# A change to a kernel

A Trainium2 kernel in Tile. Each change is traced through the code before it is run; then its result is given, and at the end why.

## The inputs

From the reference program:

~~~python
D_MODEL = 1024
BATCH = 1
SEQ = 256
DEPTH = 2
CHUNK = 64
D_A = 512
CONV_A_WIDTH = 31
D_B = 512
POOL_WINDOWS = (2, 4, 8, 16)
POOL_GROUPS = len(POOL_WINDOWS)
POOL_GROUP_DIM = D_B // POOL_GROUPS
D_MIX_EVEN = D_A + D_B
IN_EVEN = 2 * D_A + D_B
D_C = 512
CONV_C_WIDTH = 3
D_D = 512
SGU_BLOCK = 128
SGU_HEADS = 4
SGU_HEAD_DIM = D_D // SGU_HEADS
D_MIX_ODD = D_C + D_D
IN_ODD = 3 * D_C + 2 * D_D
D_FF_DENSE = 2816
N_EXPERTS = 8
TOP_K = 2
D_FF_EXPERT = 3584
ALPHA = (2 * DEPTH) ** 0.25
BETA = (8 * DEPTH) ** -0.25
LN_EPS = 1e-5
N_EVEN = (DEPTH + 1) // 2
N_ODD = DEPTH // 2
kernel_name = "hybrid_conv_pool_shortconv_sgu_moe_deepnorm"
~~~

The reference program's inputs, by name, type and shape:

~~~text
x: float32 [1, 256, 1024]
even_w_in: float32 [1, 1024, 1536]
even_conv_a_w: float32 [1, 31, 512]
even_conv_a_b: float32 [1, 512]
even_norm_a_g: float32 [1, 512]
even_norm_a_b: float32 [1, 512]
even_pool_w: float32 [1, 4, 128, 128]
even_pool_scale: float32 [1, 512]
even_w_out: float32 [1, 1024, 1024]
even_ln1_g: float32 [1, 1024]
even_ln1_b: float32 [1, 1024]
even_ffn_w_gate: float32 [1, 1024, 2816]
even_ffn_w_up: float32 [1, 1024, 2816]
even_ffn_w_down: float32 [1, 2816, 1024]
even_ln2_g: float32 [1, 1024]
even_ln2_b: float32 [1, 1024]
odd_w_in: float32 [1, 1024, 2560]
odd_conv_c_w: float32 [1, 3, 512]
odd_sgu_norm_g: float32 [1, 512]
odd_sgu_norm_b: float32 [1, 512]
odd_sgu_w: float32 [1, 4, 128, 128]
odd_sgu_b: float32 [1, 4, 128]
odd_w_out: float32 [1, 1024, 1024]
odd_ln1_g: float32 [1, 1024]
odd_ln1_b: float32 [1, 1024]
odd_router: float32 [1, 1024, 8]
odd_moe_w_gate: float32 [1, 8, 1024, 3584]
odd_moe_w_up: float32 [1, 8, 1024, 3584]
odd_moe_w_down: float32 [1, 8, 3584, 1024]
odd_ln2_g: float32 [1, 1024]
odd_ln2_b: float32 [1, 1024]
~~~

## The kernel

This version passes the check below. Parts that the changes do not touch are left out, as marked.

~~~python
from collections import deque
from contextlib import ExitStack
import concourse.bass as bass
import concourse.tile as tile
from concourse import mybir
from concourse._compat import with_exitstack
F32 = mybir.dt.float32
F32R = mybir.dt.float32r
I32 = mybir.dt.int32
U32 = mybir.dt.uint32
AF = mybir.ActivationFunctionType
OP = mybir.AluOpType
AX = mybir.AxisListType
PSUM = bass.MemoryType.PSUM
P = 128
T = 256
D = 1024
DB = D // P
FF = 2816
FE = 3584
# ... lines 21 to 23 left out
WIN_TAPS = 31
E_TAPS = 6
LNS = ("even_ln1", "even_ln2", "odd_ln1")
RSQRT_SEED = 0x5F3759DF
HI_BUFS, LO_BUFS = 6, 5
LOOK_HI, LOOK_LO = 4, 3
# ... lines 30 to 42 stand in the diff
HOLD_EARLY, HOLD_FF = 1, 9
CUT_FF, CUT_GATE = 3, 6
FIRST_CUT = 1
WARM = (6, 0, 0)
FAST1, HI1, LO1 = True, 5, 4
# ... lines 48 to 54 stand in the diff
    def __getitem__(self, at):
        p, k, f = at
        if isinstance(k, int):
            return self.tiles[k // 4][p, k % 4, f]
        q = k.start // 4
        return self.tiles[q][p, k.start - 4 * q:k.stop - 4 * q, f]
@with_exitstack
def tile_trunk(ctx: ExitStack, tc: tile.TileContext, a: dict, out: bass.AP, caps=CAPS, starts=STARTS,
               stop=None, dump=None):
    nc = tc.nc
    te, ve, se, pe_, sy = nc.tensor, nc.vector, nc.scalar, nc.gpsimd, nc.sync
    ctx.enter_context(tc.manual_schedule())
    consts = ctx.enter_context(tc.tile_pool(name="consts", bufs=1))
    rawp = ctx.enter_context(tc.tile_pool(name="rawp", bufs=RAW_BUFS))
    hip = ctx.enter_context(tc.tile_pool(name="hip", bufs=HI_BUFS))
    lop = ctx.enter_context(tc.tile_pool(name="lop", bufs=LO_BUFS))
    tok = ctx.enter_context(tc.tile_pool(name="tok", bufs=1))
    small = ctx.enter_context(tc.tile_pool(name="small", bufs=4))
    early = ExitStack()
    fx = ctx.enter_context(tc.tile_pool(name="fx", bufs=1, side="right"))
    big = early.enter_context(tc.tile_pool(name="big", bufs=1))
    lnp = early.enter_context(tc.tile_pool(name="lnp", bufs=1))
    psum = ctx.enter_context(tc.tile_pool(name="psum", bufs=4, space=PSUM))
    def bank(tag="mm"):
        return psum.tile([P, 512], F32, name=tag, tag=tag)
    def mm(o, lhsT, rhs, start, stop):
        te.matmul(o, lhsT, rhs, start=start, stop=stop)
# ... lines 82 to 84 left out
    def cols_chunk(w, c0):
        chunks.append((lambda: w[:, c0:c0 + 256].rearrange("(k p) f -> p k f", p=P), DB, 256))
    def rows_chunk(w, r0):
        chunks.append((lambda: w[r0:r0 + 256, :].rearrange("(k p) f -> p k f", p=P), 2, D))
    def block_chunk(w, r0, c0):
        chunks.append((lambda: w[r0:r0 + 512, c0:c0 + 512].rearrange("(k p) f -> p k f", p=P), 4, 512))
    def raw_half(n):
        c, h = divmod(n, 2)
        src, k, f = chunks[c]
        if c in ahead and ahead[c] in ("whi", "wlo"):
            if c not in raws:
                pool = hip if ahead[c] == "whi" else lop
                raws[c] = [pool.tile([P, k // 2, f], F32, name=ahead[c]) for _ in range(2)]
                for i, r in enumerate(raws[c]):
                    sy.dma_start(r, src()[:, i * k // 2:(i + 1) * k // 2, :])
            return raws[c][h]
        if c not in raws:
            tag = ahead.get(c, "raw")
            raws[c] = slot_pools[tag[:2]].tile([P, k, f], F32, name="raw", tag=tag)
# ... lines 104 to 107 left out
            elif c < len(chunks) - LAST_CUT:
# ... lines 109 to 112 left out
        return raws[c][:, :, h * P:(h + 1) * P] if k == DB else raws[c][:, h * k // 2:(h + 1) * k // 2, :]
# ... lines 114 to 116 left out
    def prep(hi_to, lo_to):
        hi_to, lo_to = (min(v, 2 * len(chunks) - 1) for v in (hi_to, lo_to))
        while made["hi"] <= hi_to:
# ... lines 120 to 122 left out
            if n not in his and n not in plain:
                his[n] = hip.tile(list(r.shape), F32R, name="whi")
                se.activation(his[n], r, AF.Copy)
        while made["lo"] <= lo_to:
            n = made["lo"]
            made["lo"] += 1
            if n not in los and n not in plain:
                r = raw_half(n)
                los[n] = lop.tile(list(r.shape), F32R, name="wlo")
                ve.tensor_tensor(los[n], r, his[n].bitcast(F32), op=OP.subtract)
    def spare_half():
        if not spare:
            two = rawp.tile([P, 2, D], F32R, name="held", tag="raw")
            spare.extend((two[:, 0, :], two[:, 1, :]))
        return spare.pop(0)
    def hold(n):
        r = raw_half(n)
        for d in (his, los):
            if n not in d:
                d[n] = spare_half().rearrange("p (k f) -> p k f", k=r.shape[1])
                if d is his:
                    se.activation(his[n], r, AF.Copy)
# ... lines 145 to 161 left out
    fg, fu, fd = a["even_ffn_w_gate"][0], a["even_ffn_w_up"][0], a["even_ffn_w_down"][0]
    o_in, o_out = a["odd_w_in"][0], a["odd_w_out"][0]
    mg, mu, md = a["odd_moe_w_gate"][0], a["odd_moe_w_up"][0], a["odd_moe_w_down"][0]
# ... lines 165 to 174 left out
    for i in range(NFP):
        cols_chunk(fg, i * 256)
        cols_chunk(fu, i * 256)
        if 0 < i < NFP - 1:
            rows_chunk(fd, (i - 1) * 256)
    for i in (NFP - 2, NFP - 1):
        rows_chunk(fd, i * 256)
    n_odd = 2 * len(chunks)
    for r0 in (0, 512):
        block_chunk(o_in, r0, 2048)
    for c0 in (1536, 1792, 1024, 1280, 512, 768, 0, 256):
        cols_chunk(o_in, c0)
# ... lines 187 to 193 stand in the diff
        if c in IN_HI + IN_LO:
            continue
        tag = min((v[0], t) for t, v in held_by.items() if t == "raw" or AHEAD[t][0] <= c < AHEAD[t][1])[1]
        held_by[tag] = held_by[tag][1:] + [c]
        if tag != "raw":
            ahead[n_moe // 2 + c] = tag
    passes = [[(p, n - n0) for p, n0 in starts if 0 <= n - n0 < NFB] for n in range(max(n0 for _, n0 in starts) + NFB)]
    plan = []
    for n, g in enumerate(passes):
        gate = [("g", p, f) for p, f in g]
        up = [("u", p, f) for p, f in g]
        dn = [("d", p, f) for p, f in passes[n - 1]] if n else []
        plan += gate + (dn + up if len(g) > 1 else up + dn)
    plan += [("d", p, f) for p, f in passes[-1]]
    last = starts[-1][0]
    spills, kept = {}, []
    for p, n0 in starts:
        kept = [(m, k) for m, k in kept if m + NFB > n0]
        spills[p] = []
        for _, n in _blocks(caps[p]):
            k = 2 if n == P else 1
            spills[p].append(sum(v for _, v in kept) + k > 4)
            if not spills[p][-1]:
                kept.append((n0, k))
    if len(passes[-1]) == 1 and caps[last] < P:
        plan.insert(len(plan) - 2, plan.pop(len(plan) - 5))
    def expert(p, w, r0, nr, c0, ncol):
        def src():
            if p and p not in eid_reg:
                eid_reg[p] = sy.value_load(ctli[0:1, p:p + 1], min_val=0, max_val=NE - 1)
            if p == 0:
                v = w[0, r0:r0 + nr, c0:c0 + ncol]
            else:
                v = w[bass.ds(eid_reg[p], 1), r0:r0 + nr, c0:c0 + ncol].rearrange("o r f -> (o r) f")
# ... lines 228 to 240 stand in the diff
    def stay_warm(n, w, m=None):
        m = w[:, 0:512] if m is None else m
        b = bank("acc") if n else None
        for _ in range(n):
            mm(b[:, :m.shape[1]], w[:, 0:P], m, True, True)
    ev = ctx.enter_context(ExitStack())
    evp = ev.enter_context(tc.tile_pool(name="evp", bufs=1))
# ... lines 248 to 255 left out
    X = tok.tile([P, 2, D], F32, name="tok")
# ... lines 257 to 277 left out
    def vec(n, j):
        i = 4 * names.index(n) + j
        return vecs[:, i:i + 1]
    def load_vecs():
        b = bank()
        te.transpose(b[:, 0:28], vrow, ident[:28, :28])
        te.transpose(b[:, 128:252], crow, ident[:124, :124])
        se.activation(vecs, b[:, 0:28], AF.Copy)
        se.activation(convw, b[:, 128:252], AF.Copy)
    def load_gains():
        b = bank("acc")
        te.transpose(b[:, 0:48], lrow, ident[:48, :48])
        se.activation(lnv, b[:, 0:48], AF.Copy)
    def split_T(src, dst, t):
        for q in range(2):
            b = bank()
# ... lines 294 to 296 left out
            split(dst[:, 4 * q:4 * q + 4, t * P:(t + 1) * P], dst[:, 4 * q:4 * q + 4, T + t * P:T + (t + 1) * P],
                  b3)
    def gained_T(dst, t, q, ln):
        bs = [bank("acc" if t else "mm") for _ in range(2)]
        for k in range(4):
            c = 4 * q + k
            o = bs[k // 2][:, k % 2 * P:(k % 2 + 1) * P]
            if t in quick:
                mm(o, X[:, t, c * P:(c + 1) * P], quick[t][0], True, True)
            else:
                te.transpose(o, X[:, t, c * P:(c + 1) * P], ident)
        for k in range(4):
            c = 4 * q + k
            o = bs[k // 2][:, k % 2 * P:(k % 2 + 1) * P]
# ... lines 311 to 315 left out
    def turn_split(dst, ln):
        cs = {}
        def turn(t, q, part):
            h = dst[:, 4 * q:4 * q + 4, t * P:(t + 1) * P]
            if part == 0:
                cs[t, q] = evac[0][:, 512 * q:512 * (q + 1)].rearrange("p (k f) -> p k f", k=4)
                gained_T(cs[t, q], t, q, ln)
                se.activation(h, cs[t, q], AF.Copy)
# ... lines 324 to 327 left out
    def ws_tile(w, xT, b=None, t=None):
        wh, wl = w
        if b is None:
            b = bank()
        o, ol = b, b[:, :T]
        if t is not None:
            o = ol = b.rearrange("p (s u f) -> p s u f", s=2, u=2)[:, :, t, :]
        for k in range(DB):
            x_, xl = xT[:, k, :], xT[:, k, :T]
            if t is not None:
                x_ = xl = x_.rearrange("p (s u f) -> p s u f", s=2, u=2)[:, :, t, :]
            if k < DB - 1:
                mm(o, wh[:, k, :], x_, k == 0, False)
                mm(ol, wl[:, k, :], xl, False, False)
            else:
                mm(ol, wl[:, k, :], xl, False, False)
                mm(o, wh[:, k, :], x_, False, True)
        return b
    evac = []
    def combine(b, o=None):
        c = evac[0][:, 1024 + T * (evac[1] % 2):][:, 0:T]
        se.activation(c, b[:, T:], AF.Copy)
        if o is None:
            o = evac[0][:, T * (evac[1] % 4):][:, 0:T]
        evac[1] += 1
        ve.tensor_tensor(o, b[:, :T], c, op=OP.add)
        return o
    def wm(o, lh, ll, wh, wl, start, stop):
        mm(o, lh, wh, start, False)
        mm(o, ll, wh, False, False)
        mm(o, lh, wl, False, stop)
    def split(dst_hi, dst_lo, y, scale=None):
        if scale is None:
            se.activation(dst_hi, y, AF.Copy)
            ve.tensor_tensor(dst_lo, y, dst_hi.bitcast(F32), op=OP.subtract)
        else:
            se.activation(dst_hi, y, AF.Copy, scale=scale)
            ve.scalar_tensor_tensor(dst_lo, y, scale, dst_hi.bitcast(F32), op0=OP.mult, op1=OP.subtract)
    def rstd_of(v):
        n = v.shape[1]
        def new(name):
            return small.tile([P, n], F32, name=f"{name}{n}", bufs=4 if n == 1 else 2)
        def times(y, h):
            u = new("ln_u")
# ... lines 372 to 377 left out
        e, y = new("ln_v"), new("ln_y")
        ve.tensor_scalar(e, v, EPS, None, op0=OP.add)
        ve.tensor_scalar(y.bitcast(I32), e.bitcast(I32), -0.5, float(RSQRT_SEED), op0=OP.mult, op1=OP.add)
        h = [new("ln_h") for _ in range(2)]
        for a_, f in zip(h, (-0.5, -1.6875)):
            ve.tensor_scalar(a_, e, f, None, op0=OP.mult)
        u, t, z, r = times(y, h[0]), new("ln_t"), new("ln_z"), new("ln_y")
        ve.scalar_tensor_tensor(t, u, 5.0 / 3.0, u, op0=OP.add, op1=OP.mult)
        ve.scalar_tensor_tensor(z, t, 1.25, y, op0=OP.add, op1=OP.mult)
# ... lines 387 to 393 stand in the diff
        return slice(h * 512, (h + 1) * 512)
    def stats(parts):
        st = small.tile([P, len(parts), 6], F32, name="ln_st")
        for i, s in enumerate(parts):
            ve.bn_stats(st[:, i, :], s)
        return aggregate(st)
    def residual(xres, acc, t, h, st):
        s = slice(h * 512, (h + 1) * 512)
        ve.scalar_tensor_tensor(xres[:, t, s], xres[:, t, s], ALPHA, acc, op0=OP.mult, op1=OP.add)
        ve.bn_stats(st[:, h, :], xres[:, t, s])
    quick = {}
    def unit(t, st, fast):
# ... lines 406 to 412 stand in the diff
                s = slice(h * 512, (h + 1) * 512)
                se.activation(r[:, s], r[:, s], AF.Identity, bias=off)
            rs = rstd_of(mv[:, 1:2])
            diag = lnp.tile([P, P], F32, name="rstds", bufs=2)
            ve.tensor_scalar(diag, ident, rs, None, op0=OP.mult)
            quick[t] = diag, rs
            return
        rs = rstd_of(mv[:, 1:2])
        ve.tensor_scalar(off, mv[:, 0:1], rs, -1.0, op0=OP.mult, op1=OP.mult)
        for h in range(2):
            s = slice(h * 512, (h + 1) * 512)
            se.activation(r[:, s], r[:, s], AF.Identity, scale=rs, bias=off)
    def level(t):
        if t in quick:
            for h in range(2):
                r = X[:, t, half(h)]
                se.activation(r, r, AF.Copy, scale=quick[t][1])
    def affine(gb, t, h):
        r = X[:, t, half(h)]
        ve.tensor_tensor(r, r, gb[0][:, half(h)], op=OP.mult)
        ve.tensor_tensor(r, r, gb[1][:, half(h)], op=OP.add)
    def gains(which, rows):
        for i, w in enumerate(("_g", "_b")):
            pe_.dma_start(rows[:, i, :], bcast(a[which + w][0], D))
        return rows[:, 0, :], rows[:, 1, :]
    def residual_ln(acc, lhs, ws, which, turn, nxt, more, last=False):
        sts = [small.tile([P, 2, 6], F32, name="ln_st") for _ in range(2)]
        left = [[(h, i) for h in range(2) for i in range(len(ws))] for _ in range(2)]
        if which == "even_ln1":
            left[0].sort(key=lambda o: (o[1] > 1, o[1] if o[1] < 2 else 0))
        def rows(t, upto):
            while left[t] and len(left[t]) > 2 * len(ws) - upto:
                h, i = left[t].pop(0)
                s = half(h)
                lh, ll = lhs(i, t)
                wm(acc[t][h], lh, ll, ws[i][0][:, 0, s], ws[i][1][:, 0, s], False, i == len(ws) - 1)
        rows(0, 8)
        rows(1, 8 if last else TURN_AT[0])
        for h in range(2):
            residual(X, acc[0][h], 0, h, sts[0])
        unit(0, sts[0], not last)
        residual(X, acc[1][0], 1, 0, sts[1])
        if last:
            residual(X, acc[1][1], 1, 1, sts[1])
        turn(0, 0, 0)
        rows(1, TURN_AT[1])
        turn(0, 1, 0)
        rows(1, 8)
        turn(0, 0, 1)
        if not last:
            residual(X, acc[1][1], 1, 1, sts[1])
        turn(0, 1, 1)
        at = state["use"]
        prep(state["use"] + (more if last or not FAST1 else HI1), made["lo"] - 1)
        unit(1, sts[1], FAST1 and not last)
        prep(state["use"] + more, state["use"] + (0 if last else more - 1 if not FAST1 else LO1))
        if last:
            stay_warm(WAIT[0], ws[-1][0][:, 0, :])
        nxt(0, 0)
        if last:
# ... lines 473 to 476 left out
        if not last:
            prep(at + more, at + more - 1)
# ... lines 479 to 485 left out
    def out_proj(yT, hook=None, plain_y=None):
        acc = [[bank("acc") for _ in range(2)] for _ in range(2)]
        ks = (4, 5, 6, 7, 0, 1, 2, 3)
# ... lines 489 to 555 left out
        for _ in range(min(n, len(bg))):
# ... lines 557 to 559 left out
    held = [fx.tile([P, n, P], F32, name="diag", tag=tag) for n, tag in ((16, "ft"), (4 * E_TAPS - 16, "fd"))]
# ... lines 561 to 583 left out
    for pair in range(2):
# ... lines 585 to 599 left out
    bs = [bank("acc") for _ in range(2)]
# ... lines 601 to 618 left out
    bs = [bank("acc") for _ in range(2)]
# ... lines 620 to 626 left out
    bs = [bank("acc") for _ in range(2)]
# ... lines 628 to 639 left out
    def conv_norm(i):
# ... lines 641 to 644 left out
        bs = []
# ... lines 646 to 649 left out
        mv = small.tile([P, 2, 2], F32, name="ln_mv2", bufs=1)
# ... lines 651 to 708 left out
        ve.tensor_tensor(s, s, sg, op=OP.mult)
# ... lines 710 to 719 left out
    acc, lhs, ws = out_proj(yT, hook, yb if PLAIN_Y else None)
    ev.close()
    fe = ctx.enter_context(tc.tile_pool(name="fe", bufs=1, side="right"))
    evac.append(fe.tile([P, 2048], F32, name="evac", tag="fe"))
# ... lines 724 to 732 left out
    acc = [[bank("acc") for _ in range(2)] for _ in range(2)]
# ... lines 734 to 751 left out
    fy = ctx.enter_context(tc.tile_pool(name="fy", bufs=1, side="right"))
    slot_pools.update(ra=rawp, f0=fx, f1=fx, fd=fx, ft=fx, fe=fe, fa=fy, fb=fy, fc=fy)
    fa = fy.tile([P, 2, 1024], F32, name="fa")
    fb = fy.tile([P, 2 * 1024 + 4], F32, name="fb")
    fc = fy.tile([P, 4, 512], F32, name="fc")
# ... lines 757 to 779 left out
    def gate_norm(t):
        mv = stats([vd[:, t, :]])
# ... lines 782 to 796 left out
    for pair in range(2):
# ... lines 798 to 804 left out
    for pair in range(2):
# ... lines 806 to 813 left out
        ve.tensor_tensor(s, b, sbs, op=OP.add)
# ... lines 815 to 820 left out
    for pair in range(2):
# ... lines 822 to 832 left out
    for pair in range(2):
# ... lines 834 to 856 left out
    slots = {}
    for base, n in {(b0, n0) for c in caps for b0, n0 in _blocks(c)}:
        t_ = consts.tile([P, P], F32, name=f"slot{base}_{n}")
        pe_.iota(t_.rearrange("p (a s) -> p a s", s=n), pattern=[[0, P // n], [1, n]], base=base + 1,
                 channel_multiplier=0, allow_small_or_imprecise_dtypes=True)
        slots[base, n] = t_
    def cst(shape, name, dt=F32):
        return consts.tile(shape, dt, name=name)
    m8, idx, idf = cst([P, 2, NE], "m8"), cst([P, 2, NE], "idx", U32), cst([P, 2, NE], "idf")
    xrT = []
    def logits_T(t, q, part):
        if part == 0:
            if not xrT:
                two = big.tile([P, 2, DB, P], F32, name="xrt", tag="big")
                xrT.extend(two[:, i] for i in range(2))
            gained_T(xrT[t][:, 4 * q:4 * q + 4, :], t, q, "odd_ln1")
    def logits(t, part):
        if part:
            return
        b = bank()
        for k in range(DB):
            mm(b[:, :NE], xrT[t][:, k, :], rt[:, k, :], k == 0, k == DB - 1)
# ... lines 879 to 881 left out
    acc, lhs, ws = out_proj(yT)
    gb = gains("odd_ln1", fx.tile([P, 2, D], F32, name="rows", tag="fd"))
    residual_ln(acc, lhs, ws, "odd_ln1", logits_T, logits, 4, True)
# ... lines 885 to 891 left out
    ve.tensor_tensor(sel, e1, e2, op=OP.add)
# ... lines 893 to 895 left out
    se.activation(warm, sm[:, 1, 0:1], AF.Silu)
    b = bank()
    mm(b[:, 0:8], upper, sel[:, 0, :], True, True)
    mm(b[:, 8:16], upper, sel[:, 1, :], True, False)
    mm(b[:, 8:16], ones, sel[:, 0, :], False, True)
    bc = bank()
    mm(bc[:, 0:8], ones, sel[:, 0, :], True, False)
    mm(bc[:, 0:8], ones, sel[:, 1, :], False, True)
    stay_warm(WAIT[3], ws[-1][0][:, 0, :])
    s1, cnt = vals[:, 0:2, :], vals[:, 5, :]
    ve.scalar_tensor_tensor(s1, b[:, 0:16].rearrange("p (t e) -> p t e", t=2), 1.0, sel, op0=OP.add,
                            op1=OP.mult)
    gates = vals[:, 2:4, :]
    def gating():
        ve.tensor_scalar(sm[:, 2, :], sm[:, 1, :], 1.0, None, op0=OP.add)
        ve.reciprocal(sm[:, 2, :], sm[:, 2, :])
        ve.tensor_tensor(sm[:, 3, :], sm[:, 1, :], sm[:, 2, :], op=OP.mult)
        ve.tensor_tensor(e1, e1, sm[:, 2, :, None].to_broadcast([P, 2, NE]), op=OP.mult)
        ve.tensor_tensor(e2, e2, sm[:, 3, :, None].to_broadcast([P, 2, NE]), op=OP.mult)
        ve.tensor_tensor(gates, e1, e2, op=OP.add)
# ... lines 916 to 933 stand in the diff
    s1P, gateP = valsP[:, 0:2, :], valsP[:, 2:4, :]
    oh = cst([P, NE, NE], "oh")
    sq = [P, NE, NE]
    ctli = cst([P, NE + 1], "ctli", I32)
    def ranking():
        key, rank = cst([P, NE], "key"), cst([P, NE], "rank")
        ve.scalar_tensor_tensor(key, cnt, 8.0, keyofs, op0=OP.mult, op1=OP.add)
        c = mop.tile([P, 6, NE, NE], F32, name="bypos", tag="mh", bufs=2)
        ve.tensor_tensor(c[:, 0], key[:, None, :].to_broadcast(sq), key[:, :, None].to_broadcast(sq), op=OP.is_gt)
        ve.tensor_reduce(rank, c[:, 0], axis=AX.X, op=OP.add)
        ve.tensor_tensor(oh, iota_p, rank[:, None, :].to_broadcast(sq), op=OP.is_equal)
        ve.tensor_tensor(c, oh[:, None, :, :].to_broadcast([P, 6, NE, NE]),
                         vals[:, :, None, :].to_broadcast([P, 6, NE, NE]), op=OP.mult)
        ve.tensor_reduce(valsP, c, axis=AX.X, op=OP.add)
        ve.tensor_tensor(key, valsP[:, 5, :], capt, op=OP.is_gt)
        ve.tensor_copy(ctli[:, 0:NE], valsP[:, 4, :])
        ve.tensor_reduce(ctli[:, NE:NE + 1], key, axis=AX.X, op=OP.max)
    blocks = [_blocks(c) for c in caps]
    Xg, Sg = {}, {}
    many = {}
    def nth(what):
        many[what] = many.get(what, -1) + 1
        return many[what]
    def part_of(pool, tag, n, shape, dt):
        i = nth(tag)
        if i == 0:
            many[tag, 0] = pool.tile([P, n] + shape, dt, name=tag + "s", tag=tag)
        return many[tag, 0][:, i % n]
# ... lines 962 to 965 left out
    def slot64(i):
        if i % 4 == 0:
            return own()[:, 0:512].rearrange("p (k s) -> p k s", s=64)
        if "f1" not in many:
            many["f1"] = fx.tile([P, 3, DB, 64], F32, name="f1k", tag="f1")
        return many["f1"][:, i % 4 - 1]
    def own():
        if "fe" not in many:
            many["fe"] = fe.tile([P, 2048], F32, name="fek", tag="fe")
        return many["fe"]
    def picked(wide):
        i = nth(wide)
        if not wide:
            return slot64(i - 1) if i else mop.tile([P, DB, 64], F32, name="xg0", tag="xgw", bufs=1)
        return mop.tile([P, DB, 2 * P], F32R, name="xgw", bufs=1) if i % 2 else \
            fx.tile([P, DB, 2 * P], F32R, name="xgw2", tag="f0")
    def taker(p, wide):
        i = nth(("sgT", wide))
        if p in (0, last):
            return mop.tile([P, T], F32R if wide else F32, name="sgT", bufs=1)
        if not wide:
            return own()[:, 512 + T * (i % 6):][:, 0:T]
        return keep(fy, "fa")[:, 2:4, :].rearrange("p a (k s) -> p (a k) s", s=T)[:, i % 4, :]
    def plain_picked(xg, q, b):
        se.activation(xg[:, 4 * q:4 * q + 4, 0:b.shape[2]], b, AF.Copy)
    def first_picked(xg, q, b):
        for k in range(4):
            c = 4 * q + k
            g_, b_ = (lnv[:, 16 * LNS.index("odd_ln1") + i + c:][:, :1] for i in (0, 8))
            if k < 2:
                se.activation(xg[:, c, :], b[:, k, :], AF.Identity, scale=g_, bias=b_)
            else:
                ve.tensor_scalar(xg[:, c, :], b[:, k, :], g_, b_, op0=OP.mult, op1=OP.add)
    def gather(p, bi):
        base, n = blocks[p][bi]
        it, wide = slots[base, n], n == P
        S = mop.tile([P, 2, P], F32, name="S", bufs=2)
# ... lines 1003 to 1006 left out
        if p == last:
            G = mop.tile([P, 2, P], F32, name="S", bufs=2)
            for t in range(2):
                ve.tensor_scalar(G[:, t, :], it, sv[:, t, p:p + 1], gate(p, t), op0=OP.is_equal, op1=OP.mult)
        xg = picked(wide)
# ... lines 1012 to 1017 stand in the diff
                       t == 0, t == 1)
# ... lines 1019 to 1146 stand in the diff
                    ends.append((p, bi))
                else:
                    finish(p, bi)
            if p == max((n0, i, q) for i, (q, n0) in enumerate(starts) if n0 == dict(starts)[p])[2]:
                while ends:
                    finish(*ends.popleft())
    ends = deque()
    def finish(p, bi):
        at = max(clock["n"] + 2, clock["free"])
        clock["free"] = at + 8
        d = at - clock["n"]
        if blocks[p][bi][1] < P:
# ... lines 1159 to 1170 stand in the diff
        for y, b in zip(ysum[p, bi], banks):
            if f == 0:
                ve.tensor_copy(y, b)
            else:
                ve.tensor_tensor(y, y, b, op=OP.add)
    parts = {}
    def settle(p, bi, h):
        y = (ysum if spills[p][bi] else macc)[p, bi][h]
        hi, lo = (keep(fy, "fa")[:, i, :] for i in range(2))
        split(hi, lo, y)
        parts[p, bi, h] = hi, lo
    def settled(p, bi):
        if spills[p][bi]:
            parts[p, bi] = ysum[p, bi][0]
            return
        b = macc[p, bi][0]
        y = parts[p, bi] = part_of(fy, "fc", 4, [512], F32)[:, 0:b.shape[1]]
        se.activation(y, b, AF.Copy)
    def gate(p, t):
# ... lines 1190 to 1216 stand in the diff
    prep(state["use"] + FILL[0], state["use"] + FILL[1])
    drain()
    for t in range(2):
        for h in range(2):
            affine(gb, t, h)
    later(4, flip)
    prep(state["use"] + FILL[2], state["use"] + FILL[3])
    total = []
    def start_total():
        total.append(fx.tile([P, 2, D], F32, name="total", tag="ft"))
        for i in range(4):
            t, s = i // 2, slice(i % 2 * 512, (i % 2 + 1) * 512)
            later(1 + 3 * i, pe_.tensor_scalar, total[0][:, t, s], X[:, t, s], ALPHA, None, OP.mult)
    def over_capacity():
        R = total[0]
        flag = nc.values_load(ctli[0:1, NE:NE + 1], min_val=0, max_val=1)
        with tc.If(flag > 0):
            capE, over = cst([P, NE], "capE"), cst([P, 2, NE], "over")
            c = small.tile([P, NE, NE], F32, name="bypos", bufs=1)
            ve.tensor_tensor(c, oh, capt[:, :, None].to_broadcast(sq), op=OP.mult)
            ve.tensor_reduce(capE, c.rearrange("p a e -> p e a"), axis=AX.X, op=OP.add)
# ... lines 1238 to 1240 left out
            xf = fx.tile([P, DB, T], F32, name="xf", tag="f0")
            for t in range(2):
                for q in range(2):
                    b = bank()
                    for k in range(4):
                        te.transpose(b[:, k * P:(k + 1) * P], X[:, t, (4 * q + k) * P:(4 * q + k + 1) * P], ident)
                    se.activation(xf[:, 4 * q:4 * q + 4, t * P:(t + 1) * P], b.rearrange("p (k f) -> p k f", k=4),
                                  AF.Copy)
            for e in range(NE):
                with tc.For_i(0, FE, P) as f0:
                    wgu = fy.tile([P, 2, DB, P], F32, name="fbgu", tag="fc")
                    for i, w in enumerate((mg, mu)):
                        sy.dma_start(wgu[:, i], w[e][:, bass.ds(f0, P)].rearrange("(k p) f -> p k f", p=P))
                    wdt = fx.tile([P, D], F32, name="fbd", tag="f1")
                    sy.dma_start(wdt, md[e][bass.ds(f0, P), :])
                    bs = [bank(), bank()]
# ... lines 1257 to 1263 stand in the diff
                        for h in range(2):
                            sl = slice(h * 512, (h + 1) * 512)
                            b = bank()
                            mm(b, s[:, t * P:(t + 1) * P], wdt[:, sl], True, True)
                            ve.scalar_tensor_tensor(R[:, t, sl], b, over[:, t, e:e + 1], R[:, t, sl], op0=OP.mult,
                                                    op1=OP.add)
# ... lines 1270 to 1280 stand in the diff
            later(1, gather, *gathers[item])
        if n == end - IF_AT:
            drain()
            for c in range(made["hi"] // 2, state["use"] // 2 + RAW_BUFS):
                raw_half(2 * c)
            over_capacity()
# ... lines 1287 to 1299 stand in the diff
            project(*item)
    drain()
    lnf = mop.tile([P, 2, D], F32, name="lnf", tag="xgw", bufs=1)
    for i, n in enumerate(("odd_ln2_g", "odd_ln2_b")):
        pe_.dma_start(lnf[:, i, :], bcast(a[n][0], D))
    for bi in range(len(blocks[last])):
        if spills[last][bi]:
# ... lines 1307 to 1313 stand in the diff
                ve.tensor_copy(y[64:P], b[64:P])
            else:
                se.activation(ysum[last, bi][0], macc[last, bi][0], AF.Copy)
                ve.tensor_copy(ysum[last, bi][1], macc[last, bi][1])
    for t in range(2):
        for h in range(2):
            nb = len(blocks[last])
            for bi in range(nb):
                if (t, h) not in F:
                    F[t, h] = bank()
                y, r = (ysum[last, bi][h], slice(0, P)) if blocks[last][bi][1] == P else \
                    (ysum[last, bi][0], slice(64 * h, 64 * h + 64))
                mm(F[t, h], Sg[last, bi][r, t * P:(t + 1) * P].bitcast(F32), y[r],
                   bi == 0 and (t, h) not in CARRY, bi == nb - 1)
    mv = small.tile([P, 2, 2], F32, name="ln_mv2", bufs=1)
    less = small.tile([P, 2], F32, name="ln_less", bufs=1)
    y = total[0]
    for t in range(2):
        st = small.tile([P, 2, 6], F32, name="ln_st")
        for h in range(2):
            if (t, h) not in CARRY:
                ve.tensor_tensor(y[:, t, half(h)], F[t, h], y[:, t, half(h)], op=OP.add)
                F[t, h] = y[:, t, half(h)]
            ve.bn_stats(st[:, h, :], F[t, h])
        ve.bn_aggr(mv[:, t, :], st)
        ve.tensor_scalar(less[:, t:t + 1], mv[:, t, 0:1], -1.0, None, op0=OP.mult)
        for h in range(2):
            se.activation(y[:, t, half(h)], F[t, h], AF.Identity, bias=less[:, t:t + 1])
    rs = rstd_of(mv[:, :, 1])
    for t in range(2):
        for h in range(2):
            r = y[:, t, half(h)]
            ve.scalar_tensor_tensor(r, r, rs[:, t:t + 1], lnf[:, 0, half(h)], op0=OP.mult, op1=OP.mult)
            ve.tensor_tensor(r, r, lnf[:, 1, half(h)], op=OP.add)
            sy.dma_start(out[0][t * P:(t + 1) * P, half(h)], r)
# ... lines 1349 to 1355 left out
def kernel(**inputs):
# ... lines 1357 to 1360 left out
    arrays, args = {}, {}
    for name in _INS:
        v = _np.ascontiguousarray(inputs[name])
        arrays[f"in_{name}"] = v
        args[name] = nc.dram_tensor(f"in_{name}", v.shape, mybir.dt.from_np(v.dtype), kind="ExternalInput").ap()
    o = nc.dram_tensor("out_0", (1, T, D), F32, kind="ExternalOutput").ap()
    with tile.TileContext(nc) as tc:
        tile_trunk(tc, args, o)
    r = _run(nc, [arrays], core_ids=[0])
    return r.results[0]["out_0"]
~~~

## The check

Each version is built for the chip and then run in the instruction-level simulator with its race detector on. The run must end, and the outputs must be finite and agree with the reference within bounds. A version can fail by a data race, a semaphore race, a deadlock, NaN or inf, wrong values, a read of memory that it has not written, or a refusal by the build. The simulator fills memory that was never written with NaN and refuses most reads of bytes that still belong to an earlier tile. Tile gives a tile its slot at its first write; tiles of one tag take their slots in the order in which the code first writes them, while other ready work may be reordered; a deadlock over slots is found when the kernel is built.

## Change 1, to the kernel above

~~~diff
--- before.py
+++ after.py
@@ -30,13 +30,13 @@
 RAW_BUFS = 8
 WAIT = (6, 12, 6, 2)
 CARRY = {(1, 0): 1, (1, 1): 2, (0, 0): 3, (0, 1): 3}
-IF_AT = 10
+IF_AT = 7
 CARRY_AT = 1
 LAST_CUT = 2
-AHEAD = {"ft": (0, 50), "fd": (20, 24), "fa": (2, 18), "fc": (3, 48), "fe": (7, 50), "fb": (8, 56), "f0": (9, 18), "f1": (10, 60)}
+AHEAD = {"ft": (0, 50), "fd": (20, 24), "fa": (2, 17), "fc": (3, 48), "fe": (7, 50), "fb": (8, 56), "f0": (9, 16), "f1": (10, 60)}
 IN_HI, IN_LO = (15, 16, 17), (18, 19)
 TAIL, TAIL_HI, TAIL_LO = 12, 2, 1
-RANK_AT = 3
+RANK_AT = 1
 FILL = (5, 2, 5, 4)
 PUMPS = (9, 9, 10, 6, 10)
 PLAIN_B, PLAIN_Y = 0, 1
@@ -48,7 +48,8 @@
 ZL = (1, 3)
 TURN_AT = (6, 6)
 CAPS = (64, 160, 128, 128, 64, 64, 64, 64)
-STARTS = ((0, 0), (2, 4), (6, 7), (1, 11), (4, 11), (5, 14), (3, 18), (7, 21))
+STARTS = ((0, 0), (2, 2), (6, 4), (1, 6), (4, 6), (5, 8), (3, 10), (7, 12))
+FBLOCKS = ((0, 1024), (1024, 1024), (2048, 1024), (3072, 512))
 class Halves:
     def __init__(self, tiles):
         self.tiles = tiles
@@ -187,7 +188,7 @@
     for r0 in (512, 768, 0, 256):
         rows_chunk(o_out, r0)
     n_moe = 2 * len(chunks)
-    NFB = FE // 512
+    NFB = len(FBLOCKS)
     held_by = {"raw": [-1] * 8}
     held_by.update({tag: [-2] for tag in AHEAD})
     for c in range(max(c1 for _, c1 in AHEAD.values())):
@@ -228,13 +229,15 @@
             return v.rearrange("(k p) f -> p k f", p=P)
         chunks.append((src, nr // P, ncol))
     for what, p, f in plan:
-        for h in range(2):
+        f0, nf = FBLOCKS[f]
+        for h in range(nf // 256):
             if not any(n == P for _, n in _blocks(caps[p])):
                 plain.update((2 * len(chunks), 2 * len(chunks) + 1))
             if what == "d":
-                expert(p, md, f * 512 + h * 256, 256, 0, D)
+                expert(p, md, f0 + h * 256, 256, 0, D)
             else:
-                expert(p, mg if what == "g" else mu, h * 512, 512, f * 512, 512)
+                rows = D * 256 // nf
+                expert(p, mg if what == "g" else mu, h * rows, rows, f0, nf)
     for tag, cs in (("whi", IN_HI), ("wlo", IN_LO)):
         for c in cs:
             ahead[n_moe // 2 + c] = tag
@@ -387,7 +390,7 @@
         ve.scalar_tensor_tensor(r, times(z, h[1]), 2.25, z, op0=OP.add, op1=OP.mult)
         return r
     def aggregate(st):
-        mv = small.tile([P, 2], F32, name="ln_mv")
+        mv = small.tile([P, 2], F32, name="ln_mv", bufs=2)
         ve.bn_aggr(mv, st)
         return mv
     def half(h):
@@ -406,7 +409,7 @@
         r = X[:, t, :]
         quick.pop(t, None)
         mv = aggregate(st)
-        off = small.tile([P, 1], F32, name="ln_off")
+        off = small.tile([P, 1], F32, name="ln_off", bufs=2)
         if fast:
             ve.tensor_scalar(off, mv[:, 0:1], -1.0, None, op0=OP.mult)
             for h in range(2):
@@ -916,18 +919,33 @@
         ve.tensor_copy(cnt, bc[:, 0:8])
     mop = ctx.enter_context(tc.tile_pool(name="mop", bufs=2, reuse_waits="tile"))
     events = {}
-    clock = {"n": 0, "free": 0}
-    def later(d, f, *args):
-        events.setdefault(clock["n"] + d, []).append((f, args))
-    def tick():
+    clock = {"n": 0, "free": 0, "banks": 0}
+    due = deque()
+    def later(d, f, *args, banks=0):
+        events.setdefault(clock["n"] + d, []).append((f, args, banks))
+    def take(n=1):
+        clock["banks"] += n
+        assert clock["banks"] <= 4
+    def frees(f, *args, n=1):
+        def done():
+            f(*args)
+            take(-n)
+        events.setdefault(clock["n"] + 1, []).append((done, (), -n))
+    def tick(kept=0):
         clock["n"] += 1
-        for f, args in events.pop(clock["n"], ()):
+        new = events.pop(clock["n"], [])
+        for f, args, banks in new:
+            if banks < 0:
+                f(*args)
+        due.extend(e for e in new if e[2] >= 0)
+        while due and clock["banks"] + due[0][2] + kept * (due[0][2] > 0) <= 4:
+            f, args, banks = due.popleft()
             f(*args)
     def drain():
-        while events:
+        while events or due:
             tick()
-    def step():
-        tick()
+    def step(kept=0):
+        tick(kept)
         n = state["use"]
         return use(), raw_half(n)
     valsP = cst([P, 6, NE], "valsP")
@@ -1012,6 +1030,7 @@
         Xg[p, bi] = xg
         def pick(q):
             b = bank()
+            take()
             for k in range(4):
                 for t in range(2):
                     mm(b[:, k * n:(k + 1) * n], X[:, t, (4 * q + k) * P:(4 * q + k + 1) * P], S[:, t, 0:n],
@@ -1019,128 +1038,164 @@
             ks = slice(4 * q, 4 * q + 4)
             b = b[:, 0:4 * n].rearrange("p (k f) -> p k f", k=4)
             if wide:
-                later(1, split, xg[:, ks, 0:n], xg[:, ks, n:2 * n], b)
+                frees(split, xg[:, ks, 0:n], xg[:, ks, n:2 * n], b)
             else:
-                later(1, first_picked if (p, bi) == (0, 0) else plain_picked, xg, q, b)
+                frees(first_picked if (p, bi) == (0, 0) else plain_picked, xg, q, b)
         def flip():
             b = bank()
+            take()
             for t in range(2):
                 te.transpose(b[:, t * P:(t + 1) * P], G[:, t, :], ident)
             o = Sg[p, bi] = taker(p, wide)
-            later(1, se.activation, o.bitcast(F32) if p == last else o, b[:, :T], AF.Copy)
-        later(1, pick, 0)
-        later(2, pick, 1)
+            frees(se.activation, o.bitcast(F32) if p == last else o, b[:, :T], AF.Copy)
+        later(1, pick, 0, banks=1)
+        later(2, pick, 1, banks=1)
         if (p, bi) != (0, 0):
-            later(4, flip)
+            later(4, flip, banks=1)
         return flip
     sgate, mh = {}, {}
     def late():
         if "fd" not in many:
             many["fd"] = fx.tile([P, 2048], F32, name="fdk", tag="fd")
         return many["fd"]
-    def row0():
-        i = nth("row0") % 2
-        return late()[:, 512 * i:512 * (i + 1)]
-    def over_halves(p, mms):
+    def row0(i=0, n=1):
+        return late()[:, 512 * i:512 * (i + n)]
+    def over_halves(p, f, mms, kept=0):
         kinds = [n for _, n in blocks[p]]
-        for pair in range(2):
-            got = [(h,) + step() for h in (2 * pair, 2 * pair + 1)] if len(kinds) > 1 else None
-            if got is None:
-                for h in (2 * pair, 2 * pair + 1):
-                    mms[kinds[0]](h, 0, *step())
+        for pair in range(FBLOCKS[f][1] // 256):
+            hs = (2 * pair, 2 * pair + 1)
+            if len(kinds) == 1:
+                for h in hs:
+                    mms[kinds[0]](h, 0, *step(0 if h else kept))
                 continue
-            for bi in (1, 0) if pair == 0 else (0, 1):
+            got = [(h,) + step(0 if pair else kept) for h in hs]
+            for bi in (1, 0) if pair % 2 == 0 else (0, 1):
                 for h, w, raw in got:
                     mms[kinds[bi]](h, bi, w, raw)
     def project(what, p, f):
-        bs = [bank() for _ in blocks[p]]
+        nf = FBLOCKS[f][1]
+        kb, half_f = 1024 // nf, nf // 2
+        n_banks = sum(nf // 512 if n == P else 1 for _, n in blocks[p])
+        bs = []
+        def sums(bi):
+            if not bs:
+                bs.extend([bank() for _ in range(nf // 512 if n == P else 1)] for _, n in blocks[p])
+                take(n_banks)
+            return bs[bi]
         def wide_mm(h, bi, w, raw):
-            for j in range(2):
-                k = 2 * h + j
+            for j in range(kb):
+                k = kb * h + j
                 l = Xg[p, bi][:, k, :]
-                wm(bs[bi], l[:, 0:P], l[:, P:2 * P], w[0][:, j, :], w[1][:, j, :], k == 0, k == DB - 1)
+                for c, b in enumerate(sums(bi)):
+                    s = slice(512 * c, 512 * c + 512)
+                    wm(b, l[:, 0:P], l[:, P:2 * P], w[0][:, j, s], w[1][:, j, s], k == 0, k == DB - 1)
         def narrow_mm(h, bi, w, raw):
-            for j in range(2):
-                k = 2 * h + j
+            for j in range(kb):
+                k = kb * h + j
                 for c in range(2):
-                    mm(bs[bi][64 * c:64 * c + 64, 0:256], Xg[p, bi][:, k, :], raw[:, j, 256 * c:256 * c + 256],
-                       k == 0, k == DB - 1)
+                    mm(sums(bi)[0][64 * c:64 * c + 64, 0:half_f], Xg[p, bi][:, k, :],
+                       raw[:, j, half_f * c:half_f * (c + 1)], k == 0, k == DB - 1)
         def slim_mm(h, bi, w, raw):
-            for j in range(2):
+            for j in range(kb):
+                k = kb * h + j
                 for c in range(2):
-                    at = 64 * j + 32 * c
-                    mm(bs[bi][at:at + 32, 0:256], Xg[p, bi][:, 2 * h + j, 0:32], raw[:, j, 256 * c:256 * c + 256],
-                       h == 0, h == 3)
-        over_halves(p, {P: wide_mm, 64: narrow_mm, 32: slim_mm})
+                    at = 64 * (k % 2) + 32 * c
+                    mm(sums(bi)[0][at:at + 32, 0:half_f], Xg[p, bi][:, k, 0:32],
+                       raw[:, j, half_f * c:half_f * (c + 1)], k < 2, k >= DB - 2)
+        over_halves(p, f, {P: wide_mm, 64: narrow_mm, 32: slim_mm}, n_banks)
         for bi, (base, n) in enumerate(blocks[p]):
-            later(1, shaped, p, f, what, bi, bs[bi] if n == P else bs[bi][:, 0:256])
-    def shaped(p, f, what, bi, v):
-        n = v.shape[1]
-        slim = blocks[p][bi][1] == 32
-        if slim:
-            i = 512 + 5 * T * (nth("sums32") % 2)
-            t = own()[0:64, i:i + T]
-            se.activation(t, v[64:P], AF.Copy)
-            ve.tensor_tensor(t, v[0:64], t, op=OP.add)
-            v = t
+            frees(shaped, p, f, what, bi, bs[bi] if n == P else [bs[bi][0][:, 0:half_f]], n=len(bs[bi]))
+    def shaped(p, f, what, bi, vs):
+        nf = FBLOCKS[f][1]
+        wide, slim = blocks[p][bi][1] == P, blocks[p][bi][1] == 32
         if what == "g":
-            if p == 0:
-                s = mop.tile([P, n], F32, name="sgate", bufs=1)
-            elif n == 512:
-                s = row0()
+            if wide:
+                s = row0(0, 2)[:, 0:nf]
+            elif p == 0 or slim:
+                s = mop.tile([P, 512], F32, name="sgate", bufs=1)[0:64 if slim else P, 0:nf // 2]
             else:
-                i = 4 + nth("sgate") % 4
-                s = late()[:, n * i:n * (i + 1)]
+                s = row0(2 + nth("sgate") % 2)[:, 0:nf // 2]
+            sgate[p, f, bi] = s
             if slim:
-                s = s[0:64]
-            sgate[p, f, bi] = s
-            se.activation(s, v, AF.Silu)
+                v = vs[0]
+                se.activation(s, v[64:P], AF.Copy)
+                ve.tensor_tensor(s, v[0:64], s, op=OP.add)
+                vs = [s]
+            for i, v in enumerate(vs):
+                n = v.shape[1]
+                se.activation(s[:, n * i:n * (i + 1)], v, AF.Silu)
             return
         s = sgate.pop((p, f, bi))
-        ve.tensor_tensor(s, v, s, op=OP.mult)
-        later(1, turned, p, f, bi, s)
+        if slim:
+            v = vs[0]
+            for i in range(nf // 2 // T):
+                t, c = own()[0:64, 512 + 5 * T * i:][:, 0:T], slice(T * i, T * (i + 1))
+                se.activation(t, v[64:P, c], AF.Copy)
+                ve.tensor_tensor(t, v[0:64, c], t, op=OP.add)
+                ve.tensor_tensor(s[:, c], t, s[:, c], op=OP.mult)
+        else:
+            for i, v in enumerate(vs):
+                c = slice(v.shape[1] * i, v.shape[1] * (i + 1))
+                ve.tensor_tensor(s[:, c], v, s[:, c], op=OP.mult)
+        mh.setdefault((p, f), {})[bi] = []
+        for i in range(len(vs)):
+            c = slice(vs[i].shape[1] * i, vs[i].shape[1] * (i + 1))
+            later(1 + i, turned, p, f, bi, s[:, c], banks=1)
     def turned(p, f, bi, s):
         b = bank()
+        take()
         m, n = s.shape
         for k in range(n // P):
             te.transpose(b[:, k * m:(k + 1) * m], s[:, k * P:(k + 1) * P], ident[:m, :m])
-        later(1, parted if n == 512 else copied, p, f, bi, b[:, 0:n // P * m])
+        frees(parted if blocks[p][bi][1] == P else copied, p, f, bi, b[:, 0:n // P * m])
     def parted(p, f, bi, v):
         y = mop.tile([P, 4, 2 * P], F32R, name="mh", bufs=2)
         split(y[:, :, 0:P], y[:, :, P:2 * P], v.rearrange("p (k s) -> p k s", k=4))
-        mh.setdefault((p, f), {})[bi] = y
+        mh[p, f][bi].append(y)
     def copied(p, f, bi, v):
-        y = part_of(fy, "fb", 8, [256], F32) if p else mop.tile([P, 256], F32, name="mh0", tag="mh", bufs=2)
+        y = part_of(fy, "fb", 4, [512], F32) if p else mop.tile([P, 512], F32, name="mh0", tag="mh", bufs=2)
         y = y[:, 0:v.shape[1]]
         ve.tensor_copy(y, v)
-        mh.setdefault((p, f), {})[bi] = y
+        mh[p, f][bi].append(y)
     macc, ysum = {}, {}
     def down(p, f):
+        nf = FBLOCKS[f][1]
+        for bi, (_, n) in enumerate(blocks[p]):
+            while len(mh[p, f][bi]) < (nf // 512 if n == P else 1):
+                tick()
         rows = mh.pop((p, f))
         spill = spills[p]
-        for bi, (_, n) in enumerate(blocks[p]):
-            if f == 0 or spill[bi]:
-                macc[p, bi] = [bank("mm" if spill[bi] else "acc")[:, 0:256 if n == 32 else 512]
-                               for _ in range(2 if n == P else 1)]
+        n_banks = sum((2 if n == P else 1) * spill[bi] for bi, (_, n) in enumerate(blocks[p]))
+        new = [bi for bi in range(len(spill)) if f == 0 or spill[bi]]
+        def sums(bi):
+            if new:
+                for i in new:
+                    n = blocks[p][i][1]
+                    macc[p, i] = [bank("mm" if spill[i] else "acc")[:, 0:256 if n == 32 else 512]
+                                  for _ in range(2 if n == P else 1)]
+                take(n_banks)
+                new.clear()
+            return macc[p, bi]
         def ends_of(bi, j):
-            return (f == 0 or spill[bi]) and j == 0, (f == NFB - 1 or spill[bi]) and j == 3
+            return (f == 0 or spill[bi]) and j == 0, (f == NFB - 1 or spill[bi]) and j == nf // P - 1
         def wide_mm(j, bi, w, raw):
-            l = rows[bi][:, j, :]
+            l = rows[bi][j // 4][:, j % 4, :]
             for h in range(2):
                 s = slice(h * 512, (h + 1) * 512)
-                wm(macc[p, bi][h], l[:, 0:P], l[:, P:2 * P], w[0][:, 0, s], w[1][:, 0, s], *ends_of(bi, j))
+                wm(sums(bi)[h], l[:, 0:P], l[:, P:2 * P], w[0][:, 0, s], w[1][:, 0, s], *ends_of(bi, j))
         def narrow_mm(j, bi, w, raw):
             n = blocks[p][bi][1]
-            at = (j % 2 * 2 + j // 2) * n
+            nb = nf // 256
+            at = (j % nb * 2 + j // nb) * n
             for c in range(P // n):
-                mm(macc[p, bi][0][n * c:n * c + n, :], rows[bi][:, at:at + n], raw[:, 0, 8 * n * c:8 * n * (c + 1)],
+                mm(sums(bi)[0][n * c:n * c + n, :], rows[bi][0][:, at:at + n], raw[:, 0, 8 * n * c:8 * n * (c + 1)],
                    *ends_of(bi, j))
-        over_halves(p, {P: wide_mm, 64: narrow_mm, 32: narrow_mm})
+        over_halves(p, f, {P: wide_mm, 64: narrow_mm, 32: narrow_mm}, n_banks)
         if f == NFB - 1 and p == last:
             return
         for bi in range(len(blocks[p])):
             if spill[bi]:
-                later(1, spilled, p, f, bi, macc[p, bi])
+                frees(spilled, p, f, bi, macc[p, bi], n=len(macc[p, bi]))
         if f == NFB - 1:
             for bi in range(len(spill)):
                 if spill[bi]:
@@ -1159,12 +1214,12 @@
             later(d, settled, p, bi)
             k = 64 // blocks[p][bi][1]
             for i in range(2 * k):
-                later(d + 3 + (3 - k) * i, scatter_few, p, bi, i // k, i % k)
+                later(d + 3 + (3 - k) * i, scatter_few, p, bi, i // k, i % k, banks=2)
             return
         for h in range(2):
             later(d + 4 * h, settle, p, bi, h)
             for t in range(2):
-                later(d + 4 * h + 3 + t, scatter, p, bi, t, h)
+                later(d + 4 * h + 3 + t, scatter, p, bi, t, h, banks=1)
     def spilled(p, f, bi, banks):
         if f == 0:
             ysum[p, bi] = [part_of(fy, "fc", 4, [512], F32)[:, 0:b.shape[1]] for b in banks]
@@ -1190,27 +1245,28 @@
         return gates[:, t, 0:1] if p == 0 else gateP[:, t, p:p + 1]
     def scatter(p, bi, t, h):
         b = bank()
+        take()
         for i, y in enumerate(parts[p, bi, h]):
             mm(b, Sg[p, bi][:, t * P:(t + 1) * P], y, i == 0, i == 1)
-        later(1, taken, p, t, half(h), b)
+        frees(taken, p, t, half(h), b)
     def scatter_few(p, bi, t, i):
         n = blocks[p][bi][1]
         for h in range(2):
             b, c = bank(), 64 // n * h + i
+            take()
             r, b = slice(n * c, n * c + n), b[:, 0:8 * n]
             mm(b, Sg[p, bi][r, t * P:(t + 1) * P], parts[p, bi][r, :], True, True)
-            later(1, taken, p, t, slice(8 * n * c, 8 * n * c + 8 * n), b)
+            frees(taken, p, t, slice(8 * n * c, 8 * n * c + 8 * n), b)
     def taken(p, t, s, b):
         r = total[0][:, t, s]
         ve.scalar_tensor_tensor(r, b, gate(p, t), r, op0=OP.mult, op1=OP.add)
     gathers = {}
-    at = len(passes)
-    for n, g in reversed(list(enumerate(passes))):
-        for p in [p for p, f in reversed(g) if n and f == 0]:
-            at = min(at, n)
-            for bi in reversed(range(len(blocks[p]))):
-                at -= 1
-                gathers[("u",) + passes[at][-1]] = (p, bi)
+    at = len(plan)
+    for n, p in reversed([(plan.index(("g", p, 0)), p) for p, n0 in starts if n0]):
+        at = min(at, n - 1)
+        for bi in reversed(range(len(blocks[p]))):
+            at -= 1
+            gathers[plan[at]] = (p, bi)
     total_at = plan.index(("d", starts[0][0], NFB - 1)) - 3
     flip = gather(0, 0)
     gating()
@@ -1257,7 +1313,7 @@
                     for i in range(2):
                         for k in range(DB):
                             mm(bs[i][:, :T], wgu[:, i, k, :], xf[:, k, :], k == 0, k == DB - 1)
-                    s = mop.tile([P, T], F32, name="fbh", tag="sgate", bufs=1)
+                    s = mop.tile([P, 512], F32, name="fbh", tag="sgate", bufs=1)[:, 0:T]
                     se.activation(s, bs[0][:, :T], AF.Silu)
                     ve.tensor_tensor(s, s, bs[1][:, :T], op=OP.mult)
                     for t in range(2):
@@ -1270,11 +1326,12 @@
     F = {}
     def carry(t, h):
         F[t, h] = bank("acc" if t else "mm")
+        take(0 if t else 1)
         mm(F[t, h], ident, total[0][:, t, half(h)], True, False)
     end = len(plan) - len(passes[-1])
     for n, item in enumerate(plan):
         if n == RANK_AT:
-            ranking()
+            later(4, ranking)
         if n == total_at:
             start_total()
         if item in gathers:
@@ -1287,13 +1344,13 @@
         if n == end - CARRY_AT:
             for (t, h), d in CARRY.items():
                 if d < 4:
-                    later(d, carry, t, h)
+                    later(d, carry, t, h, banks=0 if t else 1)
         if n >= end:
             drain()
         if n == len(plan) - 1:
             for (t, h), d in CARRY.items():
                 if d >= 4:
-                    later(d - 3, carry, t, h)
+                    later(d - 3, carry, t, h, banks=0 if t else 1)
         if item[0] == "d":
             down(*item[1:])
         else:
@@ -1307,7 +1364,7 @@
             spilled(last, NFB - 1, bi, macc[last, bi])
         else:
             n = len(macc[last, bi])
-            ysum[last, bi] = [row0() for _ in range(n)]
+            ysum[last, bi] = [row0(i) for i in range(n)]
             if n == 1:
                 y, b = ysum[last, bi][0], macc[last, bi][0]
                 se.activation(y[0:64], b[0:64], AF.Copy)
~~~

### Trace

1. Hunks in order.
 - Constants: `IF_AT`, `RANK_AT`, the ends of `fa` and `f0` in `AHEAD`, new `STARTS`, new `FBLOCKS` (three blocks of 1024, one of 512). They move chunk order and slot lifetimes.
 - `NFB` becomes 4, and `expert` chunks become [P,2,1024] or [P,4,512].
 - `ln_mv` and `ln_off` take `bufs=2`.
 - The clock gains a bank count, a `due` queue, `frees` and `kept` (PSUM tag "mm").
 - `gather`, `project`, `shaped`, `turned`, `parted`, `copied` and `down` are reshaped: tags `sgate`, `mh`, `fd`, `fb`, `fe`.
 - `scatter` and `scatter_few` count banks, and the `gathers` placement changes.
 - `fbh` becomes a view of a [P,512] tile; `carry`, `ranking` timing and the final `row0(i)` change.

2. Plan. Writing g, u or d followed by position and block, the first items are: 0 g00, 1 u00, 2 g01, 3 u01, 4 d00, 5 g02, 6 g20, 7 d01, 8 u02, 9 u20, 10 g03, 11 g21, 12 d02, 13 d20, 14 u03, 15 u21. A 1024-wide item has 4 chunks and 8 halves; a 512-wide item has 2 and 4. Each expert still has 3·(4·3+2) = 42 chunks. The tail is g72, u72, d33, g73, u73, d72, d71, d73, 96 items in all.

3. Chunk shapes. For nf=1024, `rows = D * 256 // nf` gives 256, so a half is [P,1,1024]; `kb` is 1 and k=h runs over 0..7. For nf=512 a half is [P,2,512], `kb` is 2, and k=2h+j covers 0..7. Both halves are 4 KiB, so `whi` and `wlo` do not grow. Closed.

4. Does a weight load for position 2 read `ctli` before `ranking` writes it? The first position-2 chunk is MoE chunk 24 both before and after: the old plan's g20 also began at chunk 24. `later(4, ranking)` at item 1 fires on the fourth tick of u00, around chunk 5, where the old call came at chunk 6. The prefetch lines are left out, but the margin did not shrink.

5. Held slots. `gathers` puts position 2 at item 4 (chunks 16 to 19). Its `xgw2` takes `f0`, whose last held chunk is 9. Its flip comes about four ticks after the gather, when chunk 2, the last that `fa` holds, has been used. `late()` on `fd` first appears after g20 (chunk 27), past 24. These close on the new `AHEAD` ends.

6. Bank counter. Every `frees` event runs on the next tick, ahead of `due`, so a project's first step begins with only permanent banks held. `kept` reserves the project's banks before `sums` takes them. Position 1 takes 3, leaving one for a `turned`. Two-bank `scatter_few` calls for positions 6, 1 and 4 fall in items that hold 0 to 2 banks. The assertion is not reached on these paths.

7. Narrow transposes. With nf=1024, s is [128,512]: partitions 0..63 hold columns 0..511 and 64..127 the rest. Row block j lies at (j%4·2 + j//4)·64, which matches `at = (j % nb * 2 + j // nb) * n` with nb=4. The slim sums use `64 * (k % 2) + 32 * c`, four distinct quadrants, each started at k<2. The Trainium skill's PSUM page says the bits clear per bank and quadrant, so these groups do not clear each other. Slim scratch in `own()` is 512..767 and 1792..2047; `taker` uses 768..1791 for positions 6, 1, 4 and 5. No overlap.

8. `sgate` and `fb`. Wide gates use `late()` columns 0..1023, narrow ones other than position 0's 1024..1535 or 1536..2047. At most two narrow gates are live, as in pass 6 (positions 6 and 4). `fb` has four slots of 512, and the most live is three. Closed.

9. Tag `mh`. `parted` writes `y = mop.tile([P, 4, 2 * P], F32R, name="mh", bufs=2)` and now runs twice per 1024-wide block, since `shaped` issues `turned` for each of the two `vs`. `copied` at position 0 uses `mop.tile([P, 512], F32, name="mh0", tag="mh", bufs=2)`. That tag string names the pool of `parted`. Do two slots suffice where positions 0 and 2 overlap?
 - u02 is item 8. `shaped` runs at tick 1 of item 9, `turned` at tick 2, `copied` at tick 3: mh(0,2) takes one slot. mh(0,1) was read by d01, item 7, and is gone.
 - u20 is item 9. On item 10: tick 1 `shaped`, tick 2 first `turned`, tick 3 first `parted` and second `turned`, tick 4 second `parted`.
 - The first `parted` takes the second slot. The second `parted` needs a third tile while mh(0,2) waits for d02 (item 12) and the first (2,0) tile waits for d20 (item 13).
 Three live tiles meet two slots. In the old code a block gave one wide tile, so (0,4) and (2,0) made exactly two.

10. Could the second `parted` simply wait until d02 finishes? Its first write is `se.activation(dst_hi, y, AF.Copy)` on ScalarE, and it needs d02's reads of mh(0,2) done. The whole kernel is under `tc.manual_schedule()`, which keeps ScalarE's written order, so later ScalarE work stands behind it.
 - Between that point and d02, TensorE must run g21 (item 11), which is wide: 8 halves, each needing `whi` from `se.activation(his[n], r, AF.Copy)` in `prep`.
 - Item 10 ends at half 83; g21 is halves 84..91. `LOOK_HI` is 4 and `HI_BUFS` is 6. The lines of `use` are left out, but six slots cannot hold eight undrained halves, so at least two of these activations must wait for g21 matmuls and, with a look-ahead of 4, are written after the blocked write.
 - `tc.manual_schedule()` keeps TensorE's written order too, so d02 cannot overtake g21.
 The cycle is: second `parted` waits for d02, d02 stands behind g21, g21 waits for `whi`, `whi` stands behind the second `parted`.

11. Can the bank gate put off the second `turned` past d02? It needs one bank; at item 10 position 0 holds one and the first `turned` another, under four. It is not delayed. Even if delayed, d20 would require both tiles through its `while len(mh[p, f][bi])` loop. Pass 3 repeats the pattern with (0,3) and two tiles of (2,1).

12. Remaining places. At the IF (before g72) the last Xg of position 3 has been used by u33 and position 7's Xg is in `own()`, so `xf` on `f0` and `fbd` on `f1` find released tiles. `carry` comes at d71, some 16 ticks after d33, past position 3's `taken` calls. `sgate` grows from 1 KiB to 2 KiB; the pool total cannot be formed from the printed lines.

13. Weighing. The overlap of positions 0 and 2 needs three `mh` tiles with `bufs=2`, on every schedule that keeps each engine's written order, as `tc.manual_schedule()` does, and the blocked write stands ahead of work that would free the slot. It would be found at build. A space refusal is possible but unsupported by any total. The forecast is a slot deadlock.

Verdict before the run: it deadlocks (chance of passing: 9 in 100).

### Result

The version deadlocked.

~~~text
DeadlockException: Deadlock detected!
Tile mh_4238 (needed by I-4239, InstActivation from kernel.py::364) is waiting for a slot of tag 'mh' (without tag= or offset=, a tile's tag is its name) of pool 'mop' (bufs=2); all of that tag's slots are held by mh0_4142, mh_4220.
Tile total_4478 (needed by I-4480, InstTensorScalarPtr from kernel.py::943) is waiting for a slot of tag 'ft' of pool 'fx' (bufs=1); all of that tag's slots are held by raw_4313.
Tile raw_4413 (needed by I-4414, InstDMACopy from kernel.py::110) is waiting for a slot of tag 'raw' (without tag= or offset=, a tile's tag is its name) of pool 'rawp' (bufs=8); all of that tag's slots are held by raw_4228, raw_4251, raw_4275, raw_4297, raw_4329, raw_4335, raw_4341, raw_4353.
If the tiles on a line above must be live at the same time, raise bufs= for their tag or give some of them another tag.
  line 1424, in kernel: with tile.TileContext(nc) as tc:
~~~

## Trying a fix

Step 9 found it: mh_4238, needed by I-4239 at line 364, is the second tile of (2,0); mh0_4142 and mh_4220 hold both slots. Position 0's tiles need other storage. The xgw slot has 8 KiB, while xg0 uses only 2 KiB; position 1 takes it later.

~~~diff
--- before.py
+++ after.py
@@ -992,8 +992,12 @@
             many["fe"] = fe.tile([P, 2048], F32, name="fek", tag="fe")
         return many["fe"]
+    def first_own():
+        if "xg0" not in many:
+            many["xg0"] = mop.tile([P, 2048], F32, name="xg0", tag="xgw", bufs=1)
+        return many["xg0"]
     def picked(wide):
         i = nth(wide)
         if not wide:
-            return slot64(i - 1) if i else mop.tile([P, DB, 64], F32, name="xg0", tag="xgw", bufs=1)
+            return slot64(i - 1) if i else first_own()[:, 0:512].rearrange("p (k s) -> p k s", s=64)
         return mop.tile([P, DB, 2 * P], F32R, name="xgw", bufs=1) if i % 2 else \
             fx.tile([P, DB, 2 * P], F32R, name="xgw2", tag="f0")
@@ -1154,5 +1158,5 @@
         mh[p, f][bi].append(y)
     def copied(p, f, bi, v):
-        y = part_of(fy, "fb", 4, [512], F32) if p else mop.tile([P, 512], F32, name="mh0", tag="mh", bufs=2)
+        y = part_of(fy, "fb", 4, [512], F32) if p else first_own()[:, 512 * (1 + f % 3):512 * (2 + f % 3)]
         y = y[:, 0:v.shape[1]]
         ve.tensor_copy(y, v)
~~~

Position 0 leaves tag mh, so the wide blocks need only two slots: both tiles of (2,0) are read by d20 before u21 makes the next pair. The three 512-column parts lie past xg0 and repeat only at block 3, long after d00. The xgw slot keeps its 8 KiB and is released after d03, before position 1's gather. No space is added. A second fault hidden by the deadlock, in counts or held slots, remains the main risk. Chance of passing: 76 in 100.

The patched version passed the check.

The run confirms that the build orders all tiles and that the outputs agree; it does not test the layout on a chip, where the patched version was not run. The patch cures the fault for the check: position 0's blocks stop competing for `mh`. The whole change stays, but the `xgw` slot is now held until d03. A third `mh` slot was another place to mend, with space for it untested.

## Why change 1 failed

Rule, from the message and the given slot rule: a tile of a full tag waits until one of that tag's tiles is released. If its first write stands ahead of work that the release needs, in an engine order that is fixed, as `tc.manual_schedule()` fixes it here, nothing moves. Before the change a block was 512 wide and made one wide tile, so position 0's block 4 and position 2's block 0 filled exactly two slots. After it, position 2's block 0 alone makes two tiles, while position 0's block 2 still holds one.

On a chip. The build stops while the instructions are being ordered, so no program exists and nothing reaches a chip.

The trace in hindsight. The forecast was right. Step 9 decided it. Step 10's cycle rests on left-out lines of `use` and `prep`; the message fits it, with a ScalarE activation as the blocked instruction, but prints no `whi` wait. Step 11 has a wrong count: "position 0 holds one and the first `turned` another". At tick 3 the first `parted` runs first under `if banks < 0` and returns its bank, so one bank is held when the second `turned` is admitted, not two. Its conclusion that the bank gate does not delay it stands. Its fallback, that `d20` would require both tiles even if the second `turned` were delayed past d02, shows no deadlock: d20 comes after d02, and d02's last read would already have let a slot go. The recount agrees elsewhere: halves 84..91 for item 11, chunk 24 for position 2, 96 items. Step 12's open space doubt over `sgate` is settled by the patched version, which keeps that [P,512] tile and passes.

To carry over. When a change alters how many tiles of a shared tag are made or how long they live, count the live tiles of that tag where two users overlap, and check whether the blocked write stands ahead of work needed to release a slot.
